# A change to a kernel

A Trainium2 kernel in raw Bass. Each change is traced through the code before it is run; then its result is given, and at the end why.

## The inputs

From the reference program:

~~~python
D_MODEL = 2048
BATCH = 1
SEQ = 512
DEPTH = 1
HEAD_DIM = 128
DN_HEADS = 6
DIL_HEADS = 4
NSA_HEADS = 6
DN_WIDTH = DN_HEADS * HEAD_DIM
DIL_WIDTH = DIL_HEADS * HEAD_DIM
NSA_WIDTH = NSA_HEADS * HEAD_DIM
MIX_WIDTH = DN_WIDTH + DIL_WIDTH + NSA_WIDTH
DN_CONV = 4
DN_CHUNK = 64
DT_MIN = 1e-3
DT_MAX = 1e-1
DIL_PATTERNS = ((128, 1), (512, 4), (2048, 16))
NSA_KV_GROUPS = 2
NSA_Q_PER_KV = NSA_HEADS // NSA_KV_GROUPS
CMP_LEN = 32
CMP_STRIDE = 16
CMP_HIDDEN = 256
SLC_BLOCK = 64
SLC_TOPK = 16
SLC_LOCAL = 2
SLC_Q_BLOCK = 32
WIN = 512
NSA_KV_COLS = 3 * 2 * NSA_KV_GROUPS * HEAD_DIM
NSA_GATE_COLS = 3 * NSA_HEADS
IN_COLS = 3 * DN_WIDTH + DN_WIDTH + 2 * DN_HEADS + 3 * DIL_WIDTH + NSA_WIDTH + NSA_KV_COLS + NSA_GATE_COLS
REL_BUCKETS = 32
REL_MAX_DIST = 2048
N_BIAS_HEADS = DIL_HEADS + NSA_HEADS
D_FF = 5632
FFN_CONV = 3
Q_BLOCK = 128
EPS = 1e-6
NEG = -1e30
kernel_name = 'hybrid_deltanet_dilated_nsa_convffn'
_drawn_inputs = setup_inputs
def setup_inputs(seed: int = 0) -> dict:
    key = jax.random.key(seed)
    ks = jax.random.split(key, 17)
    f32 = jnp.float32
    L = DEPTH
    def nrm(k, shape, scale):
        return jax.random.normal(k, shape, f32) * scale
    dt = jnp.exp(jax.random.uniform(ks[5], (L, DN_HEADS), f32, minval=math.log(DT_MIN), maxval=math.log(DT_MAX)))
    return {
        'x': nrm(ks[0], (BATCH, SEQ, D_MODEL), 1.0),
        'norm1_g': 1.0 + nrm(ks[1], (L, D_MODEL), 0.02),
        'w_in': nrm(ks[2], (L, D_MODEL, IN_COLS), D_MODEL ** -0.5),
        'dn_conv': nrm(ks[3], (L, DN_CONV, 3 * DN_WIDTH), DN_CONV ** -0.5),
        'dn_a_log': jnp.log(jax.random.uniform(ks[4], (L, DN_HEADS), f32, minval=1.0, maxval=16.0)),
        'dn_dt_bias': dt + jnp.log(-jnp.expm1(-dt)),
        'dn_norm_g': 1.0 + nrm(ks[6], (L, HEAD_DIM), 0.02),
        'cmp_pos': nrm(ks[7], (L, 2, CMP_LEN, HEAD_DIM), 0.02),
        'cmp_w1': nrm(ks[8], (L, 2, CMP_LEN * HEAD_DIM, CMP_HIDDEN), (CMP_LEN * HEAD_DIM) ** -0.5),
        'cmp_w2': nrm(ks[9], (L, 2, CMP_HIDDEN, HEAD_DIM), CMP_HIDDEN ** -0.5),
        'w_out': nrm(ks[10], (L, MIX_WIDTH, D_MODEL), MIX_WIDTH ** -0.5),
        'norm2_g': 1.0 + nrm(ks[11], (L, D_MODEL), 0.02),
        'ffn_up': nrm(ks[12], (L, D_MODEL, 2 * D_FF), D_MODEL ** -0.5),
        'ffn_conv': nrm(ks[13], (L, FFN_CONV, 2 * D_FF), FFN_CONV ** -0.5),
        'ffn_down': nrm(ks[14], (L, D_FF, D_MODEL), D_FF ** -0.5),
        'rel_bias': nrm(ks[15], (N_BIAS_HEADS, REL_BUCKETS), 0.2),
        'final_g': 1.0 + nrm(ks[16], (D_MODEL,), 0.02),
    }
def setup_inputs(seed=0):
    import zlib
    import numpy as np
    out = dict(_drawn_inputs(seed))
    spreads = {}
    factors = {'norm1_g': 4.112,
     'dn_norm_g': 7.334,
     'cmp_pos': 64.0,
     'norm2_g': 12.345,
     'final_g': 8.441,
     'rel_bias': 4.345}
    for name, (base, spread) in spreads.items():
        noise = np.random.default_rng([zlib.crc32(name.encode()), seed]).standard_normal(out[name].shape)
        drawn = base * np.exp(spread * noise) if base else spread * noise
        out[name] = jnp.asarray(drawn.astype(out[name].dtype))
    for name, factor in factors.items():
        out[name] = (out[name] * factor).astype(out[name].dtype)
    return out
~~~

## The kernel

This version passes the check below. Parts that the changes do not touch are left out, as marked.

~~~python
import math
from contextlib import ExitStack, contextmanager
from itertools import islice
import numpy as np
import concourse.bass as bass
from concourse import mybir
F32 = mybir.dt.float32
F32R = mybir.dt.float32r
ALU = mybir.AluOpType
ACT = mybir.ActivationFunctionType
AX = mybir.AxisListType
P = 128
SEQ = 512
D_MODEL = 2048
HD = 128
TB = SEQ // P
KT = D_MODEL // P
# ... lines 18 to 23 left out
GT = 4
N_GROUP = FT // GT
CMP_LEN, CMP_STRIDE, CMP_HID = 32, 16, 256
N_CMP = (SEQ - CMP_LEN) // CMP_STRIDE + 1
# ... lines 28 to 32 left out
QW = 512
# ... lines 34 to 37 left out
FFN_UNIT = 4 * DN_H + 3 * DIL_H + 6 * NSA_G + 2 * 4 + NSA_H + KT
# ... lines 39 to 50 left out
    def at(self, k=0, div=1, scale=1):
        v = scale * ((self.n + k) // div)
        return v if self.reg is None else self.reg * (scale * self.per // div) + v
# ... lines 54 to 61 left out
        for c, per, _ in counts:
# ... lines 63 to 68 left out
def program(nc, t):
    with ExitStack() as ctx:
        def sem(name):
            return ctx.enter_context(nc.semaphore(name))
# ... lines 73 to 77 left out
        w_raw = sb(ctx, "w_raw", [P, 2, 4 * QW])
# ... lines 79 to 82 left out
        eps_t = sb(ctx, "eps_t", [P, 1])
        one_t = sb(ctx, "one_t", [P, 1])
        bank = [ctx.enter_context(nc.psum_tensor(f"bank{i}", [P, QW], F32)) for i in range(8)]
        PB, W = bank[:4], bank[4:]
# ... lines 87 to 93 left out
        hi_done = sem("hi_done")
        lo_done = sem("lo_done")
        q_used = sem("q_used")
        pe_q, act_q, dve_q, sp_u = Count(), Count(), Count(), Count()
# ... lines 98 to 157 left out
        def project(pe, pb, kt, tiles=None):
# ... lines 159 to 162 left out
            hi, lo = (h_hi[:, kt, :], h_lo[:, kt, :]) if tiles is None else tiles[kt]
# ... lines 164 to 169 left out
        def filler(pe, units, before=None, first=0, done=0):
# ... lines 171 to 201 left out
        r_root, r_ok = sem("rms_root"), sem("rms_ok")
        with ExitStack() as c1, nc.Block() as block:
# ... lines 204 to 207 left out
            g1_in, const_ready, xh_hi, xh_lo, sq_a, ss_v = (
# ... lines 209 to 211 left out
            def _(sp):
                def x_piece(i):
                    a, e = X_PIECES[i]
                    sp.dma_start(xt[:, a:e, :], t["x_t"][:, a:e, :]).then_inc(x_in[i], 16)
                def first_quarter(i):
                    sp.dma_start(w_raw[:, 0, i * QW:(i + 1) * QW], t["weights"][0, :, i * QW:(i + 1) * QW])\
                        .then_inc(first_in[i], 16)
                x_piece(0)
                sp.dma_start(g1[:], t["g1"]).then_inc(g1_in, 16)
                for i in range(4):
                    first_quarter(i)
                    x_piece(i + 1)
                sp_u.n = 1
                load_unit(sp)
                sp.dma_start(sw[:], t["w_small"]).then_inc(in_small, 16)
                sp.dma_start(bl[:], t["bias_lhs"]).then_inc(bias_in, 16)
                sp.dma_start(oh[:], t["onehot"]).then_inc(bias_in, 16)
                sp.dma_start(cst[:], t["cst"]).then_inc(const_in, 16)
                sp.dma_start(ab[:], t["ab"]).then_inc(in_small, 16)
                load_unit(sp)
                load_unit(sp)
            @block.gpsimd
            def _(pool):
                nc.gpsimd.memset(eps_t[:], EPS).then_inc(const_ready, 1)
                nc.gpsimd.memset(one_t[:], 1.0).then_inc(const_ready, 1)
            @block.scalar
            def _(act):
# ... lines 239 to 262 left out
            def _(dve):
                dve.wait_ge(g1_in, 16)
                for i, (a, e) in enumerate(X_PIECES):
                    for kt in range(a, e):
                        dve.wait_ge(xh_hi, kt + 1)
                        nc.vector.scalar_tensor_tensor(h_lo[:, kt, :], xt[:, kt, :], g1[:, kt:kt + 1],
                                                       h_hi[:, kt, :].bitcast(F32), ALU.mult, ALU.subtract)\
                            .then_inc(xh_lo, 1)
                    if i < 4:
                        split_lo(dve, 1)
                split_lo(dve, 1)
                for c in range(1, 4):
                    split_lo(dve, 1)
                    dve.wait_ge(sq_a, c + 1)
                    if c > 1:
                        dve.wait_ge(ss_v, c - 1)
                    nc.vector.tensor_tensor(sq[:, 0:4, :], sq[:, 0:4, :], sq[:, 4 * c:4 * c + 4, :], ALU.add)\
                        .then_inc(ss_v, 1)
                split_lo(dve, 4)
                dve.wait_ge(r_root, 1)
                nc.vector.reciprocal(r_row[:], r_row[:]).then_inc(r_ok, 1)
            @block.tensor
            def _(pe):
                for u in range(2):
                    for kt in range(KT):
                        if u == 0:
                            pe.wait_ge(xh_lo, kt + 1)
                        project(pe, u, kt)
                pe.wait_ge(const_in, 16)
                pe.wait_ge(ss_v, 3)
                for k in range(4):
                    m = nc.tensor.matmul(W[3][:], ones, sq[:, k, :], start=(k == 0), stop=(k == 3))
                m.then_inc(ss_ps, 1)
                for kt in range(THIRD_EARLY):
                    project(pe, 2, kt)
        with ExitStack() as c2, nc.Block() as block:
# ... lines 299 to 305 left out
            ssq, rms = sb(c2, "dn_ssq", [P, TB]), sb(c2, "dn_rms", [P, TB])
# ... lines 307 to 367 left out
            def small_act(act):
# ... lines 369 to 372 left out
                astep(nc.scalar.activation(eb[:], sk[:, :, 0:DN_H].rearrange("p b h -> p h b"), ACT.Exp,
                                           scale=-1.0))
                astep(nc.scalar.activation(gate[:], sk[:, :, 2 * DN_H:].rearrange("p b c -> p c b"), ACT.Exp,
                                           scale=-1.0))
# ... lines 377 to 701 left out
            def _(sp):
                sp.dma_start(cwa[:], t["dn_conv"]).then_inc(par_in, 16)
                sp.dma_start(ng[:], t["dn_norm"]).then_inc(par_in, 16)
                load_unit(sp)
                sp.wait_ge(rev_sb, 2)
                sp.dma_start(row_d.ap()[:, :], rev[:]).then_inc(stored, 16)
                load_unit(sp)
                for i in range(0, 6, 2):
                    spread_bias(sp, range(i, i + 2))
                    load_unit(sp)
                spread_bias(sp, range(6, DIL_H + NSA_H))
                for h in range(DN_H):
                    load_units(sp, (16 + 16 * min(h + 1, DN_H - 1) + 12 * (h == DN_H - 1) + AHEAD + 3) // 4)
                    if h:
                        store_head(sp, h - 1)
                load_unit(sp)
                store_head(sp, DN_H - 1)
            @block.tensor
            def _(pe):
                fill = filler(pe, 4, first=2, done=THIRD_EARLY)
                fill(KT - THIRD_EARLY)
                small_pe(pe)
                bias_pe(pe)
                fill(4)
                rms_turn_pe(pe)
                small_turn_pe(pe)
                fill(8)
                cumulate_pe(pe)
                fill(1000)
                dn_pe(pe, 0, 4, first=True)
                with repeat(pe, DN_H - 2, (pe_q, 16, "dn_pe quarters")) as i:
                    dn_pe(pe, i + 1, 4)
                dn_pe(pe, DN_H - 1, 3, last=True)
            @block.scalar
            def _(act):
                act.wait_ge(in_small, 32)
                nc.scalar.activation(sw_hi[:], sw[:], ACT.Copy).then_inc(sm_hi, 1)
                silu_part(act, 0)
                small_act(act)
                split_hi(act, 2)
                dn_act(act, 0, 16, False)
                with repeat(act, DN_H - 2, (act_q, 16, "dn_act quarters"), (act_c, TICKS["dn_act"], "dn_act")) as i:
                    dn_act(act, i + 1, 16, False)
                dn_act(act, DN_H - 1, 12, True)
            @block.vector
            def _(dve):
                dve.wait_ge(sm_hi, 1)
                nc.vector.tensor_tensor(sw_lo[:], sw[:], sw_hi[:].bitcast(F32), ALU.subtract).then_inc(sm_lo, 1)
                dve.wait_ge(par_in, 32)
                for _ in conv_steps(dve, 0):
                    pass
                bias_dve(dve)
                small_dve(dve)
                gate_step(dve, 0)
                split_lo(dve, 2)
                nc.vector.memset(S[:], 0.0).then_inc(o_v, 1)
                dn_dve(dve, 0, 16, False, first=True)
                with repeat(dve, DN_H - 2, (dve_q, 16, "dn_dve quarters"), (dve_c, TICKS["dn_dve"], "dn_dve")) as i:
                    dn_dve(dve, i + 1, 16, False)
                dn_dve(dve, DN_H - 1, 12, True)
# ... lines 762 to 774 left out
        def attend_pe(pe, n, k, q, v, lg, PT, out, start, stop, fill, fills, after=None):
# ... lines 776 to 820 left out
        def attend_act(act, n, lg, nm, den, PT, first, split):
# ... lines 822 to 828 left out
            for b in range(TB):
                act.wait_ge(att_m, 4 * n + b + 1)
                nc.scalar.activation(lg[:, b, 0:(b + 1) * P], lg[:, b, 0:(b + 1) * P], ACT.Exp,
                                     bias=nm[:, b:b + 1], accum_out=den[:, b:b + 1]).then_inc(att_e, 1)
# ... lines 833 to 838 left out
        with ExitStack() as c3, nc.Block() as block:
# ... lines 840 to 871 left out
            def dil_dve(dve, n):
# ... lines 873 to 877 left out
                def bias(a, e):
# ... lines 879 to 888 left out
            def _(sp):
                load_table(sp, tab, range(DIL_H), TW_DIL)
                for n in range(DIL_H):
                    load_units(sp, (Q3 + 12 * (n + 1) + AHEAD + 3) // 4)
                    sp.wait_ge(ob_v, n + 1)
                    sp.dma_start(mix_d[DN_H + n, :, :], ob[0][:]).then_inc(stored, 16)
            @block.tensor
            def _(pe):
                with repeat(pe, DIL_H // 2, (pe_q, 24, "dil_pe quarters")) as i:
                    dil_pe(pe, 2 * i)
                    dil_pe(pe, 2 * i + 1)
            @block.scalar
            def _(act):
                with repeat(act, DIL_H // 2, (act_q, 24, "dil_act quarters")) as i:
                    dil_act(act, 2 * i)
                    dil_act(act, 2 * i + 1)
            @block.vector
            def _(dve):
                take_qk(dve, 0)
                for n in range(DIL_H):
                    dil_dve(dve, n)
# ... lines 910 to 941 left out
        with ExitStack() as c4, nc.Block() as block:
# ... lines 943 to 1054 left out
            def nsa_act(act, r, last):
# ... lines 1056 to 1070 left out
                def exps(t):
                    b = t % TB
                    act.wait_ge(att_m, 4 * n0 + t + 1)
                    nc.scalar.activation(lg[:, b, 0:(b + 1) * P], lg[:, b, 0:(b + 1) * P], ACT.Exp,
                                         bias=nm[:, b:b + 1], accum_out=den[:, b:b + 1]).then_inc(att_e, 1)
# ... lines 1076 to 1101 left out
            def take_q(dve, r):
                for g in range(NSA_G):
                    dve.wait_ge(q_used, Q_HEAD + 8 * r - 4 * (1 - g))
                    nc.vector.scalar_tensor_tensor(qs[g][:], PB[g][:], SCALE, r_row[:], ALU.mult, ALU.mult).then_inc(q_ev, 1)
# ... lines 1106 to 1109 left out
            def nsa_dve(dve, r, last):
# ... lines 1111 to 1115 left out
                def bias_of(g):
                    hd = NSA_R * g + r
                    def bias(a, e, s=1):
# ... lines 1119 to 1167 left out
                for g in range(NSA_G):
                    dve.wait_ge(att_o, N4 + 4 * r + 2 * g + 2)
                    nc.vector.tensor_copy(ob[g][:], PB[2 + g][:]).then_inc(o_v4, 1)
                dve.wait_ge(o_v4, 2 * r + 2)
            @block.sync
            def _(sp):
# ... lines 1174 to 1179 left out
                sp.wait_ge(q_used, Q_HEAD - 4)
                load_table(sp, tab, range(DIL_H, DIL_H + NSA_H), TW_NSA)
                for r in range(NSA_R):
                    load_units(sp, (Q_HEAD + 8 * min(r + 1, NSA_R - 1) + AHEAD + 3) // 4 + (r == NSA_R - 1))
                    if r == NSA_R - 1:
                        sp.wait_ge(q_used, Q_HEAD + 8 * r)
# ... lines 1186 to 1196 left out
            def _(pe):
# ... lines 1198 to 1204 left out
                def mlp_quarter(i, q):
                    s = pe_q.n % RING
                    pe.wait_ge(lo_done, pe_q.at(1))
# ... lines 1208 to 1213 left out
                    m.then_inc(q_used, 1)
# ... lines 1215 to 1263 left out
            def _(act):
                split_hi(act, 4)
                for n, (kind, u) in enumerate(KV_ORDER):
                    if kind == "unit" and u in V_UNITS:
                        act.wait_ge(q_used, unit_end(u))
                        if u in V_UNITS[2:]:
                            act.wait_ge(kv_tr, V_UNITS.index(u) - 1)
                        nc.scalar.activation(KV_DST[u], PB[u % 4][:], ACT.Copy).then_inc(v_ev, 1)
                    if kind == "mlp" and u % MLP == MLP - 1:
                        act.wait_ge(q_used, Q4 + 4 * (n + 1))
# ... lines 1274 to 1280 left out
                    if kind == "unit" and u in BLOCKS_AT:
                        i = BLOCKS_AT.index(u)
                        act.wait_ge(cb_v, i + 1)
                        nc.scalar.activation(cb_hi[i], cb, ACT.Copy).then_inc(cb_a, 1)
# ... lines 1285 to 1289 left out
            def _(dve):
# ... lines 1291 to 1295 left out
                def blocks(i):
                    for g in range(NSA_G):
                        for a in range(2):
                            src = lg[:, 2 * i + g, CMP_STRIDE * a:CMP_STRIDE * (a + N_CMP)]\
                                .rearrange("p (c l) -> p c l", l=CMP_STRIDE)
                            dst = cb[:, CMP_STRIDE * a:CMP_STRIDE * (a + 1), g * N_CMP:(g + 1) * N_CMP]\
# ... lines 1302 to 1308 left out
                def blocks_lo(i):
                    dve.wait_ge(cb_a, i + 1)
                    nc.vector.tensor_tensor(cb_lo[i], cb, cb_hi[i].bitcast(F32), ALU.subtract).then_inc(cb_l, 1)
                    dve.wait_ge(cb_l, i + 1)
                def take_unit(u):
                    dve.wait_ge(q_used, unit_end(u))
                    nc.vector.tensor_tensor(KV_DST[u], PB[u % 4][:], r_row[:], ALU.mult).then_inc(kx_ev, 1)
# ... lines 1316 to 1353 left out
        CG = D_MODEL // QW
        HALF = SEQ // 2
        FAR, FARQ = 4, 4 * FFN_UNIT
        STEPQ, N_STEP = 18, CG * (N_GROUP - 1)
        c5 = ctx.enter_context(ExitStack())
        x1 = sb(c5, "x1_t", [P, KT, SEQ])
        f_hi, f_lo = sb(c5, "w_hi_far", [P, FAR, QW], F32R), sb(c5, "w_lo_far", [P, FAR, QW], F32R)
# ... lines 1361 to 1363 left out
        g2, fg = sb(c5, "n2_g", [P, KT]), sb(c5, "fin_g", [P, KT])
        fwg = sb(c5, "ffn_wg", [P, 2, 6 * GT])
        p5, ones_f = sb(c5, "ffn_p5", [P, HALF]), sb(c5, "ffn_ones", [P, P])
# ... lines 1367 to 1381 left out
        ssq, sq = ob
        xr_in, g2_in, wo_free, h2_a, h2_v, sq_a, ss_v = (
            sem(n) for n in ("xr_in", "n2_g_in", "wo_free", "h2_a", "h2_v", "x1_sq", "x1_ss"))
        Q5 = Q_HEAD + 8 * (NSA_R - 1)
        def far_hi(act, src):
            if act_q.n >= FARQ + FAR:
                act.wait_ge(q_used, act_q.at(1 - FAR))
            nc.scalar.activation(f_hi[:, act_q.n % FAR, :], src, ACT.Copy).then_inc(hi_done, 1)
            act_q.n += 1
        def far_lo(dve, src):
            dve.wait_ge(hi_done, dve_q.at(1))
            s = dve_q.n % FAR
            nc.vector.tensor_tensor(f_lo[:, s, :], src, f_hi[:, s, :].bitcast(F32), ALU.subtract).then_inc(lo_done, 1)
            dve_q.n += 1
        def unit_hi(act, n=1):
            for _ in range(n):
                act.wait_ge(raw_in[(act_q.n // 4) % 2], act_q.at(8, div=8, scale=16))
# ... lines 1399 to 1402 left out
        def h2_high(act, d):
            nc.scalar.activation(h2(d, 0), pair3(x1[:, d, :]), ACT.Copy, scale=g2[:, d:d + 1]).then_inc(h2_a, 1)
        def h2_low(dve, d):
            dve.wait_ge(h2_a, d + 1)
            nc.vector.scalar_tensor_tensor(h2(d, 1), pair3(x1[:, d, :]), g2[:, d:d + 1], h2(d, 0).bitcast(F32),
                                           ALU.mult, ALU.subtract).then_inc(h2_v, 1)
        def square(act, d):
            act.wait_ge(ss_v, d + 1)
            nc.scalar.activation(sq[:], x1[:, d, :], ACT.Square).then_inc(sq_a, 1)
        def add_square(dve, d):
            dve.wait_ge(sq_a, d + 1)
            dve.wait_ge(ss_v, d + 1)
            nc.vector.tensor_tensor(ssq[:], ssq[:], sq[:], ALU.add).then_inc(ss_v, 1)
        def residual(dve, d):
            dve.wait_ge(q_used, Q5 + (4 * (d + 1) if d > 1 else 10 + d))
            nc.vector.tensor_tensor(x1[:, d, :], x1[:, d, :], PB[d % 4][:], ALU.add).then_inc(wo_free, 1)
            dve.wait_ge(wo_free, 4 + d + 1)
        with nc.Block() as block:
            @block.sync
            def _(sp):
                for c in range(CG):
                    sp.dma_start(x1[:, 4 * c:4 * c + 4, :], t["x_t"][:, 4 * c:4 * c + 4, :]).then_inc(xr_in, 16)
                sp.dma_start(g2[:], t["g2"]).then_inc(g2_in, 16)
                sp.dma_start(fg[:], t["final_g"]).then_inc(g2_in, 16)
                sp.dma_start(fwg[:], t["ffn_conv"][:, 0:2, :]).then_inc(g2_in, 16)
                load_units(sp, FFN_UNIT)
                load_unit(sp)
            @block.tensor
            def _(pe):
                for u, kt in WO_FRONT[len(WO_EARLY):]:
                    pe.wait_ge(m_lo, len(MIX_EARLY) if kt < MIX_LATE[0] else KT)
                    project(pe, u, kt, MIX)
                for d in range(3, KT):
                    pe.wait_ge(wo_free, d + 1)
                    for kt in range(KT):
                        project(pe, d % 4, kt, MIX)
            @block.scalar
            def _(act):
                for i in range(len(MIX_EARLY), KT):
                    mix_hi(act, i)
                for d in range(KT):
                    if d < KT - 2:
                        split_hi(act, 4 if d != 1 else 0)
                    elif d == KT - 2:
                        unit_hi(act, FAR)
                    if d < KT - 1:
                        act.wait_ge(wo_free, 4 + d + 1)
                        square(act, d)
                act.wait_ge(g2_in, 48)
                act.wait_ge(lo_done, FARQ)
                for d in range(H2A):
                    h2_high(act, d)
            @block.vector
            def _(dve):
                dve.sem_inc(wo_free, 4)
                for i in range(len(MIX_EARLY), KT):
                    mix_lo(dve, i)
                dve.wait_ge(m_lo, KT)
                nc.vector.memset(ssq[:], 0.0).then_inc(ss_v, 1)
                for d in range(KT):
                    if d < KT - 2:
                        split_lo(dve, 4 if d != 1 else 0)
                    elif d == KT - 2:
                        unit_lo(dve, FAR)
                    if d == 0:
                        dve.wait_ge(xr_in, 64)
                    if d < KT - 1:
                        residual(dve, d)
                        add_square(dve, d)
                dve.wait_ge(g2_in, 48)
                for d in range(H2A):
                    h2_low(dve, d)
        Q7 = Q5 + 16 * CG
        assert Q7 == FARQ
        QS = Q7 + 8 * GT
        QF = QS + STEPQ * N_STEP
        class Step:
            def __init__(self, k):
                self.k = k
            def at(self, mult, off):
                return mult * self.k + off
            def group(self):
                return self.k // CG + 1
# ... lines 1486 to 1493 left out
        LAST = (piece(BX11, 0), piece(BX11, 1), piece(BX12, 0), piece(BX12, 1),
# ... lines 1495 to 1497 left out
        with ExitStack() as c7, nc.Block() as block:
# ... lines 1499 to 1501 left out
            UG1_LOW, UV1_LOW, UV0_LOW = flat[:, 1:6:4, :], flat[:, 3:6:2, :], flat[:, 2:5:2, :]
            us = (ug, uv)
            r2 = r_row
            (sc_v, conv_v7, tap_a, silu7, prod_v, gh_a, gl_v, dn_free, dn_ps, taps_in, s_v, cp_a, c_v, t_hi, t_lo) = (
                sem(f"ffn_{n}") for n in ("scaled conv tap silu prod g_hi g_lo down_free down_ps taps_in "
                                          "sums copied corner t_hi t_lo").split())
# ... lines 1508 to 1518 stand in the diff
                        pe.wait_ge(wo_free, 4 + KT - 4 + u + 1)
                    else:
                        pe.wait_ge(sc_v, u - 3)
                    for kt in range(KT):
                        s = pe_q.n % FAR
                        if u == 0:
                            pe.wait_ge(h2_v, kt + 1)
                        if kt % 4 == 0:
                            pe.wait_ge(lo_done, pe_q.at(1))
                        k = slice(kt % 4 * P, (kt % 4 + 1) * P)
                        for n, (w, part) in enumerate(((f_hi, 0), (f_lo, 0), (f_hi, 1))):
                            m = nc.tensor.matmul(pair3(PB[u % 4][:]), w[:, s, k], h2(kt, part),
                                                 start=(kt == 0 and n == 0), stop=(kt == KT - 1 and n == 2))
                        if kt % 4 == 3:
                            m.then_inc(q_used, 1)
                            pe_q.n += 1
                    if u == 0:
                        pe.wait_ge(ss_v, KT + 1)
                        nc.tensor.matmul(W[0][:], ones_f[:], ssq[:], start=True, stop=True).then_inc(rms_ps, 1)
            def product_pe(pe, bank, moving, wide, fresh, done):
                both, main = bank[:], bank[:, 0:HALF]
                for half in range(2):
                    s = pe_q.n % FAR
                    pe.wait_ge(lo_done, pe_q.at(1))
                    for kt in range(4):
                        w_h, w_l = (w[:, s, kt * P:(kt + 1) * P] for w in (f_hi, f_lo))
# ... lines 1545 to 1553 left out
                    m.then_inc(q_used, 1)
                    pe_q.n += 1
            def down_quarter_pe(pe, st, group, kt):
                s = pe_q.n % FAR
                pe.wait_ge(lo_done, pe_q.at(1))
                if st.k % CG == 0:
                    pe.wait_ge(gl_v, st.at(1, kt + 1))
                x = g_tile(group, kt)
                for b in range(4):
                    if kt == 0:
                        pe.wait_ge(dn_free, st.at(4, b + 1))
                    for n, (w, part) in enumerate(((f_hi, 0), (f_lo, 0), (f_hi, 1))):
                        m = nc.tensor.matmul(W[b][:], w[:, s, b * P:(b + 1) * P], x[:, part, :],
# ... lines 1567 to 1597 stand in the diff
                pe.wait_ge(cp_a, st.at(5, 1))
                product_pe(pe, A, Y11, False, True, False)
                pe.wait_ge(c_v, st.at(3, 1))
                product_pe(pe, Bk, Y21, True, True, True)
                down_quarter_pe(pe, st, down, 0)
                pe.wait_ge(cp_a, st.at(5, 7))
                product_pe(pe, A, T2, True, False, False)
# ... lines 1605 to 1616 left out
            def tap_of(group, v, k, j):
                n = (v * 3 + k) * GT + j
                return fwg[:, group % 2, n:n + 1]
            def tap(act, v, group, j):
                nc.scalar.activation((cg, cv)[v], us[v], ACT.Copy, scale=tap_of(group, v, 2, j)).then_inc(tap_a, 1)
            def step_hi(act, st, j):
# ... lines 1623 to 1644 left out
                elif n == 16:
                    act.wait_ge(in_x22, st.at(16, IN0 + one))
                far_hi(act, SOURCES[n])
            LAST_READY = {4: (in_x21, 1), 6: (in_x22, 1), 8: (in_da, 1), 9: (in_db, 1), 10: (in_x11, 2), 12: (in_x12, 2),
                          14: (in_x21, 2)}
            def last_hi(act, n):
                if n in LAST_READY:
# ... lines 1652 to 1658 stand in the diff
                nc.scalar.activation(dst, src, ACT.Copy).then_inc(cp_a, 1)
            def step_act(act, st):
                A, C = PB[st.k % 2], PB[3]
                up, j = st.k // CG + 1, st.k % CG
                pup, pj = (up, j - 1) if j else (up - 1, GT - 1)
                def q(n):
                    return st.at(STEPQ, QS + n)
                step_hi(act, st, 4)
                step_hi(act, st, 5)
                act.wait_ge(q_used, q(2))
                copy_out(act, ug[:, 0:HALF], A[:, 0:HALF])
# ... lines 1670 to 1674 left out
                act.wait_ge(q_used, q(7))
# ... lines 1676 to 1678 left out
                act.wait_ge(q_used, q(9))
                act.wait_ge(c_v, st.at(3, 3))
                copy_out(act, p5[:], C[:, 0:HALF])
                act.wait_ge(prod_v, st.at(1, 4))
                nc.scalar.activation(g_tile(pup, pj)[:, 0, :], cg, ACT.Copy).then_inc(gh_a, 1)
# ... lines 1684 to 1688 left out
                act.wait_ge(gl_v, st.at(1, 4))
# ... lines 1690 to 1692 left out
                act.wait_ge(q_used, q(15))
# ... lines 1694 to 1699 left out
                act.wait_ge(q_used, q(18))
                copy_out(act, UV0_LOW, halves(A))
            def step_lo(dve, j):
                far_lo(dve, SOURCES[j % STEPQ])
            def scale_up(dve, v):
                nc.vector.tensor_tensor(us[v], us[v], r2[:], ALU.mult).then_inc(sc_v, 1)
            def conv_up(dve, v, done, group, j):
                dst, u = (cg, cv)[v], us[v]
                dve.wait_ge(sc_v, done)
                dve.wait_ge(tap_a, done)
                link(dve, nc.vector.scalar_tensor_tensor(dst[:, 1:SEQ], u[:, 0:SEQ - 1], tap_of(group, v, 1, j),
                                                         dst[:, 1:SEQ], ALU.mult, ALU.add))
                nc.vector.scalar_tensor_tensor(dst[:, 2:SEQ], u[:, 0:SEQ - 2], tap_of(group, v, 0, j),
                                               dst[:, 2:SEQ], ALU.mult, ALU.add).then_inc(conv_v7, 1)
# ... lines 1714 to 1717 left out
            def gate_lo(dve, n, group, j):
# ... lines 1719 to 1721 left out
                nc.vector.tensor_tensor(x[:, 1, :], cg, x[:, 0, :].bitcast(F32), ALU.subtract).then_inc(gl_v, 1)
            def down_add(dve, st, b):
                d = 4 * (st.k % CG) + b
                dve.wait_ge(q_used, st.at(STEPQ, QS + 16))
                dve.wait_ge(dn_free, st.at(4, 4 + b))
                nc.vector.tensor_tensor(x1[:, d, :], x1[:, d, :], W[b][:], ALU.add).then_inc(dn_free, 1)
            def first_sum(dve, st):
                dve.wait_ge(in_x21, st.at(16, IN0 + 16))
                dve.wait_ge(in_x22, st.at(16, IN0 + 16))
                nc.vector.tensor_tensor(BX21, BX21, BX22, ALU.add).then_inc(s_v, 1)
            def second_sum(dve, st):
                dve.wait_ge(s_v, st.at(4, 1))
                dve.wait_ge(in_x11, st.at(16, IN0 + 16))
                dve.wait_ge(lo_done, st.at(STEPQ, QS + 2))
                nc.vector.tensor_tensor(BX11, BX21, BX11, ALU.subtract).then_inc(s_v, 1)
            def fourth_sum(dve, st):
                dve.wait_ge(s_v, st.at(4, 2))
                dve.wait_ge(lo_done, st.at(STEPQ, QS + 4))
                nc.vector.tensor_tensor(BX12, BX12, BX11, ALU.subtract).then_inc(s_v, 1)
            def third_sum(dve, st):
                dve.wait_ge(lo_done, st.at(STEPQ, QS + 9))
                nc.vector.tensor_tensor(BX21, BX22, BX11, ALU.subtract).then_inc(s_v, 1)
            def added(dve, dst, src):
                link(dve, nc.vector.tensor_tensor(dst, dst, src, ALU.add))
            def corner(dve, dst, src):
                nc.vector.tensor_tensor(dst, dst, src, ALU.add).then_inc(c_v, 1)
            def step_dve(dve, st, nxt, before=True):
# ... lines 1749 to 1751 left out
                def add(b):
# ... lines 1753 to 1776 left out
                dve.wait_ge(q_used, st.at(STEPQ, QS + 4))
# ... lines 1778 to 1789 left out
                dve.wait_ge(q_used, st.at(STEPQ, QS + 12))
# ... lines 1791 to 1817 left out
            def t_high(act, T, a, src):
                nc.scalar.activation(y[:, T[a], :, 0, :], src, ACT.Copy).then_inc(t_hi, 1)
            def t_low(dve, T, a, src):
                dve.wait_ge(t_hi, 2 * T_ORDER[T] + a + 1)
                nc.vector.tensor_tensor(y[:, T[a], :, 1, :], src, y[:, T[a], :, 0, :].bitcast(F32), ALU.subtract).then_inc(t_lo, 1)
# ... lines 1823 to 1825 left out
            def t1_raw(dve, k):
                dve.wait_ge(h2_a, KT + k + 1)
                t_raw(dve, k, HALF, t1f[:, k // 4, k % 4, 1, :], t2f[:, k // 4, k % 4, 0, :])
            def t2_raw(dve, k):
                dve.wait_ge(h2_v, KT + k + 1)
                t_raw(dve, 8 + k, HALF, t2f[:, k // 4, k % 4, 1, :], t1f[:, k // 4, k % 4, 1, :])
# ... lines 1832 to 1834 left out
            def t3_raw(dve, k):
                dve.wait_ge(h2_a, KT + 8 + k + 1)
                t_raw(dve, 8 + k, HALF, t3f[:, k // 4, k % 4, :], t3f[:, k // 4, k % 4, :])
            @block.sync
            def _(sp):
                load_units(sp, FFN_UNIT + 2 * GT)
                src = t["ffn"]
                def load(dst, row, a, n, signal):
                    s = src[row, :, a * QW:(a + n) * QW] if isinstance(row, int) else \
                        src[bass.ds(row, 1), :, a * QW:(a + n) * QW].rearrange("u p n -> p (u n)")
                    sp.dma_start(dst, s).then_inc(signal, 16)
                load(piece(BD, 0), 0, 8, 1, in_da)
                load(piece(BD, 1), 0, 9, 1, in_db)
                sp.wait_ge(lo_done, QS - 4)
                load(BX11, 0, 0, 2, in_x11)
                load(BX12, 0, 2, 2, in_x12)
                sp.wait_ge(lo_done, QS)
                load(BX21, 0, 4, 2, in_x21)
                load(BX22, 0, 6, 2, in_x22)
                for s in range(N_STEP):
                    def split(n):
                        sp.wait_ge(lo_done, s * STEPQ + (QS + n))
                    split(5)
# ... lines 1858 to 1860 left out
                    if s % CG == 1 and s // CG + 2 < N_GROUP:
                        group = s // CG + 2
                        sp.wait_ge(conv_v7, 8 * (group - 1))
                        sp.dma_start(fwg[:, group % 2, :], t["ffn_conv"][:, group, :]).then_inc(taps_in, 16)
                    split(10)
                    load(piece(BD, 1), s, 11, 1, in_db)
                    split(12)
                    load(BX12, s + 1, 2, 2, in_x12)
                    split(13)
                    load(piece(BD, 0), s + 1, 8, 1, in_da)
                    split(15)
                    load(BX21, s + 1, 4, 2, in_x21)
                    split(16)
                    load(piece(BD, 1), s + 1, 9, 1, in_db)
                    split(18)
                    load(BX22, s + 1, 6, 2, in_x22)
                sp.wait_ge(lo_done, QF + 2)
                load(BX11, N_STEP, 10, 2, in_x11)
                sp.wait_ge(lo_done, QF + 4)
# ... lines 1880 to 1888 stand in the diff
                first_up_pe(pe)
# ... lines 1890 to 1904 stand in the diff
                    .then_inc(h2_a, 1)
            def t3_first(act, k):
                nc.scalar.activation(t3f[:, k // 4, k % 4, :], x1[:, k, HALF:], ACT.Copy, scale=g2[:, k:k + 1])\
                    .then_inc(h2_a, 1)
            def between_act(act, j, half, n):
                if (j, half) == (0, 1):
                    t1_first(act, 2 * n)
# ... lines 1912 to 1940 left out
            @block.scalar
            def _(act):
# ... lines 1943 to 1946 left out
                for j in range(GT):
# ... lines 1948 to 1950 left out
                    if j == 0:
                        act.wait_ge(rms_ps, 1)
                        nc.scalar.activation(r2[:], W[0][:], ACT.Sqrt, bias=eps_t[:], scale=1.0 / D_MODEL).then_inc(rms_root, 1)
                    else:
                        act.wait_ge(gl_v, j)
                    act.wait_ge(sc_v, 2 * j + 1)
                    tap(act, 0, 0, j)
                    for n in range(4):
                        if j < GT - 1:
# ... lines 1960 to 1965 left out
                    if j < GT - 1:
# ... lines 1967 to 1969 left out
                        nc.scalar.activation(g_tile(0, j)[:, 0, :], cg, ACT.Copy).then_inc(gh_a, 1)
                act.wait_ge(q_used, QS)
                act.wait_ge(cp_a, 5)
                copy_out(act, uv, PB[3][:])
                act.wait_ge(h2_v, KT + 32)
                for a in range(2):
                    t_high(act, T3, a, t3f[:, a])
# ... lines 1977 to 2008 stand in the diff
                for d in range(H2A, KT):
                    h2_low(dve, d)
                add_square(dve, KT - 1)
                for j in range(GT):
                    for n in range(4):
                        unit_lo(dve, 1)
                        between_dve(dve, j, 0, n)
                    if j == 0:
                        dve.wait_ge(rms_root, 1)
                        nc.vector.reciprocal(r2[:], r2[:]).then_inc(rms_ok, 1)
                        dve.wait_ge(rms_ok, 1)
                    dve.wait_ge(q_used, Q7 + 8 * j + 4)
                    nc.vector.tensor_tensor(ug, PB[2 * (j % 2)][:], r2[:], ALU.mult).then_inc(sc_v, 1)
                    conv_up(dve, 0, 2 * j + 1, 0, j)
                    if j < GT - 1:
# ... lines 2024 to 2026 left out
                        dve.wait_ge(q_used, Q7 + 8 * j + 8)
                        nc.vector.tensor_tensor(uv, PB[2 * (j % 2) + 1][:], r2[:], ALU.mult).then_inc(sc_v, 1)
# ... lines 2029 to 2039 left out
                dve.wait_ge(cp_a, 6)
                dve.sem_inc(c_v, 2)
                for k in range(N_STEP):
                    step_dve(dve, Step(k), Step(k + 1) if k < N_STEP - 1 else None, k > 0)
                st = Step(N_STEP)
                dve.wait_ge(cp_a, st.at(5, 6))
# ... lines 2046 to 2079 stand in the diff
    nf = np.maximum(n, 1).astype(np.float32)
    large = exact + (np.log(nf / np.float32(exact)) / np.float32(math.log(REL_MAX / exact))
                     * np.float32(BUCKETS - exact)).astype(np.int32)
    return np.where(n < exact, n, np.minimum(large, BUCKETS - 1))
def constant_tiles():
    i, j = np.arange(P)[:, None], np.arange(P)[None, :]
    def level(b):
# ... lines 2087 to 2094 left out
    for n, b in enumerate(LEVELS):
# ... lines 2096 to 2106 left out
def stream(w_in, cmp_w1, w_out, ffn_up, ffn_down):
# ... lines 2108 to 2116 left out
    for h in range(DN_H):
        for part in range(4):
            columns(w_in, part * dn_w + h * HD)
    for h in range(DIL_H):
        for part in range(3):
            columns(w_in, dil0 + part * dil_w + h * HD)
# ... lines 2123 to 2131 left out
    for u, part in enumerate(parts):
# ... lines 2133 to 2204 left out
~~~

## The check

Each version is built for the chip and then run in the instruction-level simulator with its race detector on. The run must end, and the outputs must be finite and agree with the reference within bounds. A version can fail by a data race, a semaphore race, a deadlock, NaN or inf, wrong values, a read of memory that it has not written, or a refusal by the build. The simulator fills memory that was never written with NaN and refuses most reads of bytes that still belong to an earlier tile. The race detector takes semaphore waits and drains, with what follows from them, as order. Queue order serves between TensorE's matmuls and transposes, except in the row-tile case below; on another engine it does not order a compute instruction's write after an earlier compute instruction's read, whatever the distance. It also counts as data races, when nothing orders them, two engines on one PSUM bank and 32-partition quadrant, reads included; two matmuls from different row tiles of one tiling mode into one bank and quadrant; and two Pool instructions in which different Q7 cores both read or both write the same 16 partitions, the cores being counted from each operand's start partition. A wait on an engine's compute instruction covers its earlier compute instructions. Most reads of SBUF or PSUM bytes last written under another tensor's name are refused, padding included.

## Change 1, to the kernel above

~~~diff
--- before.py
+++ after.py
@@ -1508,11 +1508,23 @@
             in_x11, in_x12, in_x21, in_x22, in_da, in_db = block_in
             IN0 = 16
             SQ_SUMMED, SQ_SLOTS = KT - 4, 8
-            OUT_PIECES = (*((d, d + 2) for d in range(0, KT - 2, 2)), (KT - 2, KT - 1), (KT - 1, KT))
-            def fin_square(d):
+            FIN_N = 2 * KT
+            OUT_PIECES = (*((0, d, d + 4) for d in range(0, KT, 4)), *((1, d, d + 2) for d in range(0, KT - 2, 2)),
+                          (1, KT - 2, KT - 1), (1, KT - 1, KT))
+            COLS = (slice(0, HALF), slice(HALF, SEQ))
+            FIRST_HALF = (*((c, kt) for c in range(2) for kt in range(GT - 1)), (0, GT - 1), (1, GT - 1),
+                          *((c, kt) for c in range(2, CG) for kt in range(GT)))
+            LAST_DONE = (*(FIRST_HALF.index((c, GT - 1)) + 1 for c in range(CG)), *(16 + GT * (c + 1) for c in range(CG)))
+            def fin_square(h, d):
                 k = d % SQ_SLOTS
-                return w_raw[:, k // 4, k % 4 * SEQ:(k % 4 + 1) * SEQ]
-            rms_ps, rms_root, rms_ok, fin_v, out_s = (sem(f"rms_{n}") for n in "sum_ps root2 ok2 scaled out".split())
+                return w_raw[:, k // 4, k % 4 * SEQ + h * HALF:k % 4 * SEQ + (h + 1) * HALF]
+            rms_ps, rms_root, rms_ok, fin_v, ss_p, out_s = (
+                sem(f"rms_{n}") for n in "sum_ps root2 ok2 scaled sum_p out".split())
+            def last_weights(q):
+                if q < FAR:
+                    return f_hi[:, (QF + q) % FAR, :], f_lo[:, (QF + q) % FAR, :]
+                a, k = (q - FAR) // 2, 2 * ((q - FAR) % 2)
+                return tuple(y[:, a, k + part].rearrange("p h n -> p (h n)") for part in range(2))
             def first_up_pe(pe):
                 for u in range(2 * GT):
                     if u < 4:
@@ -1567,31 +1579,32 @@
                                              start=(kt == 0 and n == 0), stop=(kt == GT - 1 and n == 2))
                 m.then_inc(q_used, 1)
                 pe_q.n += 1
-            def last_bank(c, b):
-                return PB[(0, 2, 3, 1)[b]] if c % 2 == 0 else W[b]
-            def last_quarter_pe(pe, c, kt):
-                s = pe_q.n % FAR
-                pe.wait_ge(lo_done, pe_q.at(1))
-                if c == 0:
-                    pe.wait_ge(gl_v, N_STEP + kt + 1)
+            def last_bank(n, b):
+                return (PB[(0, 2, 3, 1)[b]] if n % 2 == 0 else W[b])[:, 0:HALF]
+            def last_quarter_pe(pe, h, c, kt):
+                n, q = CG * h + c, GT * c + kt
+                if h == 0:
+                    pe.wait_ge(lo_done, QF + q + 1)
+                    if c == 0:
+                        pe.wait_ge(gl_v, N_STEP + kt + 1)
+                hi, lo = last_weights(q)
                 x = g_tile(N_GROUP - 1, kt)
                 for b in range(4):
                     if kt == 0:
-                        if c:
-                            pe.wait_ge(dn_free, 4 * N_STEP + 4 * (c - 1) + b + 1)
+                        if n:
+                            pe.wait_ge(dn_free, 4 * N_STEP + 4 * (n - 1) + b + 1)
                         elif b == 0:
                             pe.wait_ge(cp_a, 6 + 5 * (N_STEP - 1))
                         elif b < 3:
                             pe.wait_ge(c_v, 3 * N_STEP + b)
                         else:
                             pe.wait_ge(cp_a, 6 + 5 * N_STEP)
-                    for n, (w, part) in enumerate(((f_hi, 0), (f_lo, 0), (f_hi, 1))):
-                        m = nc.tensor.matmul(last_bank(c, b)[:], w[:, s, b * P:(b + 1) * P], x[:, part, :],
-                                             start=(kt == 0 and n == 0), stop=(kt == GT - 1 and n == 2))
+                    for i, (w, part) in enumerate(((hi, 0), (lo, 0), (hi, 1))):
+                        m = nc.tensor.matmul(last_bank(n, b), w[:, b * P:(b + 1) * P], x[:, part, COLS[h]],
+                                             start=(kt == 0 and i == 0), stop=(kt == GT - 1 and i == 2))
                     if kt == GT - 1 and b < 3:
                         m.then_inc(dn_ps, 1)
                 m.then_inc(q_used, 1)
-                pe_q.n += 1
             def step_pe(pe, st):
                 A, Bk, C = PB[st.k % 2], PB[2], PB[3]
                 down = st.k // CG
@@ -1652,7 +1665,13 @@
                     signal, times = LAST_READY[n]
                     per_step = 2 if signal in (in_da, in_db) else 1
                     act.wait_ge(signal, IN0 + 16 * (per_step * N_STEP + times))
-                far_hi(act, LAST[n])
+                if n == FAR:
+                    act.wait_ge(q_used, QF - 2)
+                nc.scalar.activation(last_weights(n)[0], LAST[n], ACT.Copy).then_inc(hi_done, 1)
+            def last_lo(dve, n):
+                dve.wait_ge(hi_done, QF + n + 1)
+                hi, lo = last_weights(n)
+                nc.vector.tensor_tensor(lo, LAST[n], hi.bitcast(F32), ALU.subtract).then_inc(lo_done, 1)
             def halves(bank):
                 return bank[:].rearrange("p (h n) -> p h n", h=2)
             def copy_out(act, dst, src):
@@ -1880,9 +1899,9 @@
                 load(BX12, N_STEP + 1, 0, 2, in_x12)
                 sp.wait_ge(lo_done, QF + 6)
                 load(BX21, N_STEP + 1, 2, 2, in_x21)
-                for a, e in OUT_PIECES:
-                    sp.wait_ge(fin_v, e)
-                    sp.dma_start(t["out"][:, a:e, :], x1[:, a:e, :]).then_inc(out_s, 16)
+                for h, a, e in OUT_PIECES:
+                    sp.wait_ge(fin_v, KT * h + e)
+                    sp.dma_start(t["out"][:, a:e, COLS[h]], x1[:, a:e, COLS[h]]).then_inc(out_s, 16)
                 sp.wait_ge(out_s, 16 * len(OUT_PIECES))
             @block.tensor
             def _(pe):
@@ -1890,15 +1909,22 @@
                 pe.wait_ge(t_lo, 6)
                 for k in range(N_STEP):
                     step_pe(pe, Step(k))
+                for c, kt in FIRST_HALF:
+                    last_quarter_pe(pe, 0, c, kt)
+                root = PB[0][:, HALF:]
                 for c in range(CG):
                     for kt in range(GT):
+                        if (c, kt) == (1, 2):
+                            pe.wait_ge(ss_p, KT)
+                            nc.tensor.matmul(root, ones_f[:], ssq[:, COLS[0]], start=True, stop=True).then_inc(rms_ps, 1)
                         if (c, kt) == (CG - 1, GT - 1):
-                            pe.wait_ge(ss_v, KT + 1 + SQ_SUMMED)
-                            nc.tensor.matmul(PB[0][:], ones_f[:], ssq[:], start=True, stop=False)
-                        last_quarter_pe(pe, c, kt)
+                            pe.wait_ge(ss_p, KT + SQ_SUMMED)
+                            pe.wait_ge(rms_root, 2)
+                            nc.tensor.matmul(root, ones_f[:], ssq[:, COLS[1]], start=True, stop=False)
+                        last_quarter_pe(pe, 1, c, kt)
                 for d in range(SQ_SUMMED, KT):
-                    pe.wait_ge(sq_a, KT + d + 1)
-                    m = nc.tensor.matmul(PB[0][:], ones_f[:], fin_square(d), start=False, stop=(d == KT - 1))
+                    pe.wait_ge(sq_a, 2 * KT + d + 1)
+                    m = nc.tensor.matmul(root, ones_f[:], fin_square(1, d), start=False, stop=(d == KT - 1))
                 m.then_inc(rms_ps, 1)
             def t1_first(act, k):
                 nc.scalar.activation(t2f[:, k // 4, k % 4, 0, :], x1[:, k, 0:HALF], ACT.Copy, scale=g2[:, k:k + 1])\
@@ -1977,32 +2003,61 @@
                 for k in range(N_STEP):
                     step_act(act, Step(k))
                 st = Step(N_STEP)
+                last_hi(act, 4)
+                last_hi(act, 5)
                 act.wait_ge(sc_v, st.at(2, 8))
                 tap(act, 1, N_GROUP - 1, GT - 1)
-                last_hi(act, 4)
+                last_hi(act, 6)
+                last_hi(act, 7)
                 act.wait_ge(prod_v, st.at(1, 4))
                 nc.scalar.activation(g_tile(N_GROUP - 1, GT - 1)[:, 0, :], cg, ACT.Copy).then_inc(gh_a, 1)
-                for n in range(5, 8):
+                for n in range(8, 16):
                     last_hi(act, n)
-                for d in range(KT):
-                    if d % 4 == 0 and 0 < d < KT - 4:
-                        for n in range(d + 4, d + 8):
-                            last_hi(act, n)
-                    act.wait_ge(dn_free, 4 + 4 * N_STEP + d + 1)
+                def root(h):
+                    act.wait_ge(rms_ps, 2 + h)
+                    nc.scalar.activation(r2[:, COLS[h]], PB[0][:, HALF:], ACT.Sqrt, bias=eps_t[:], scale=1.0 / D_MODEL)\
+                        .then_inc(rms_root, 1)
+                for i in range(FIN_N):
+                    h, d = i // KT, i % KT
+                    if i == KT + 4:
+                        root(0)
+                    act.wait_ge(dn_free, 4 + 4 * N_STEP + i + 1)
                     if d >= SQ_SLOTS:
-                        act.wait_ge(ss_v, KT + 1 + d - SQ_SLOTS + 1)
-                    nc.scalar.activation(fin_square(d), x1[:, d, :], ACT.Square).then_inc(sq_a, 1)
-                act.wait_ge(rms_ps, 2)
-                nc.scalar.activation(r2[:], PB[0][:], ACT.Sqrt, bias=eps_t[:], scale=1.0 / D_MODEL).then_inc(rms_root, 1)
-            def square_sum(dve, d):
-                dve.wait_ge(sq_a, KT + d + 1)
-                if d:
-                    dve.wait_ge(ss_v, KT + 1 + d)
-                    nc.vector.tensor_tensor(ssq[:], ssq[:], fin_square(d), ALU.add).then_inc(ss_v, 1)
-                else:
-                    nc.vector.tensor_copy(ssq[:], fin_square(d)).then_inc(ss_v, 1)
+                        act.wait_ge(ss_p, i - SQ_SLOTS + 1)
+                    nc.scalar.activation(fin_square(h, d), x1[:, d, COLS[h]], ACT.Square).then_inc(sq_a, 1)
+                root(1)
+            @block.gpsimd
+            def _(pool):
+                pool.wait_ge(gl_v, N_STEP + GT)
+                for i in range(KT + SQ_SUMMED):
+                    h, d = i // KT, i % KT
+                    if d == 0:
+                        continue
+                    dst = ssq[:, COLS[h]]
+                    pool.wait_ge(sq_a, KT + i + 1)
+                    if d > 1:
+                        pool.wait_ge(ss_p, i)
+                    other = fin_square(h, 0) if d == 1 else dst
+                    nc.gpsimd.tensor_tensor(dst, other, fin_square(h, d), ALU.add).then_inc(ss_p, 2 if d == 1 else 1)
             @block.vector
             def _(dve):
+                def last_add(dve, h, c):
+                    n = CG * h + c
+                    for b in range(4):
+                        if b < 3:
+                            dve.wait_ge(dn_ps, 3 * n + b + 1)
+                        else:
+                            dve.wait_ge(q_used, QF + LAST_DONE[n])
+                        dve.wait_ge(dn_free, 4 + 4 * N_STEP + 4 * n + b)
+                        dst = x1[:, 4 * c + b, COLS[h]]
+                        nc.vector.tensor_tensor(dst, dst, last_bank(n, b), ALU.add).then_inc(dn_free, 1)
+                def recip(dve, h):
+                    dve.wait_ge(rms_root, 2 + h)
+                    nc.vector.reciprocal(r2[:, COLS[h]], r2[:, COLS[h]]).then_inc(rms_ok, 1)
+                    dve.wait_ge(rms_ok, 2 + h)
+                def scale(dve, h, d):
+                    x = x1[:, d, COLS[h]]
+                    nc.vector.scalar_tensor_tensor(x, x, fg[:, d:d + 1], r2[:, COLS[h]], ALU.mult, ALU.mult).then_inc(fin_v, 1)
                 dve.sem_inc(dn_free, 4)
                 link(dve, nc.vector.memset(ones_f[:], 1.0))
                 residual(dve, KT - 1)
@@ -2046,34 +2101,31 @@
                 dve.wait_ge(c_v, st.at(3, 3))
                 added(dve, uv, low)
                 scale_up(dve, 1)
+                last_lo(dve, 4)
                 conv_up(dve, 1, st.at(2, 8), N_GROUP - 1, GT - 1)
                 product_gate(dve, st.at(1, 4))
-                far_lo(dve, LAST[4])
+                last_lo(dve, 5)
                 gate_lo(dve, st.at(1, 4), N_GROUP - 1, GT - 1)
-                for n in range(5, 8):
-                    far_lo(dve, LAST[n])
-                for c in range(CG):
-                    if 0 < c < CG - 1:
-                        for n in range(4):
-                            far_lo(dve, LAST[4 * c + 4 + n])
-                    for b in range(4):
-                        if b < 3:
-                            dve.wait_ge(dn_ps, 3 * c + b + 1)
-                        else:
-                            dve.wait_ge(q_used, QF + 4 * (c + 1))
-                        dve.wait_ge(dn_free, 4 + 4 * N_STEP + 4 * c + b)
-                        dst = x1[:, 4 * c + b, :]
-                        nc.vector.tensor_tensor(dst, dst, last_bank(c, b)[:], ALU.add).then_inc(dn_free, 1)
-                        if 0 < 4 * c + b < SQ_SUMMED:
-                            square_sum(dve, 4 * c + b - 1)
-                    if c == CG - 2:
-                        square_sum(dve, SQ_SUMMED - 1)
-                dve.wait_ge(rms_root, 2)
-                nc.vector.reciprocal(r2[:], r2[:]).then_inc(rms_ok, 1)
-                dve.wait_ge(rms_ok, 2)
+                for n in range(6, 10):
+                    last_lo(dve, n)
+                last_add(dve, 0, 0)
+                last_lo(dve, 10)
+                last_lo(dve, 11)
+                last_add(dve, 0, 1)
+                for n in range(12, 16):
+                    last_lo(dve, n)
+                last_add(dve, 0, 2)
+                last_add(dve, 0, 3)
+                last_add(dve, 1, 0)
+                recip(dve, 0)
+                last_add(dve, 1, 1)
+                for c in range(2, CG):
+                    for d in range(8 * (c - 2), 8 * (c - 1)):
+                        scale(dve, 0, d)
+                    last_add(dve, 1, c)
+                recip(dve, 1)
                 for d in range(KT):
-                    nc.vector.scalar_tensor_tensor(x1[:, d, :], x1[:, d, :], fg[:, d:d + 1], r2[:], ALU.mult, ALU.mult)\
-                        .then_inc(fin_v, 1)
+                    scale(dve, 1, d)
 def rel_bucket(dist):
     exact = BUCKETS // 2
     n = np.maximum(dist, 0)
~~~

### Trace

**1. The diff, hunk by hunk.**
- Constants: `FIN_N = 32`; `OUT_PIECES` carry a half; `COLS` splits 512 columns into two 256-column halves; `FIRST_HALF` reorders quarters; `fin_square(h, d)` takes half a `w_raw` slot; new semaphore `ss_p`; `last_weights(q)` puts quarters 4 to 15 in `y`.
- `last_bank`/`last_quarter_pe`: n = 4h + c runs 0 to 7; even n uses `PB[0,2,3,1]`, odd n uses `W`, columns 0:256.
- `last_hi`/`last_lo`: explicit slots, `hi_done`, `lo_done`.
- SP: output stores by half, on `fin_v`.
- PE: two rms sums into `root = PB[0][:, HALF:]`, on `ss_p`, `rms_root`, `sq_a`.
- ACT: 32 half squares, `root(0)` before i = 20, `root(1)` last.
- Pool: new stream that sums squares into `ssq`.
- DVE: `last_add`, `recip`, `scale`, and the new order.

**2. Weights in `y`.** For q = 4, a = 0, k = 0; for q = 15, a = 5, k = 2. Blocks k + part run 0 to 3, each 2 x 256 = 512 columns, so 12 quarters take 24 separate blocks. Could the last product still read `y` when `last_hi(4)` writes, given the wait is only `QF - 2`? The last `step_act` ends behind `act.wait_ge(q_used, q(18))`, which is 18(N-1) + QS + 18 = QF, earlier on the same queue. Every product quarter is finished by then.

**3. `hi_done`/`lo_done` values.** `last_hi(n)` brings `hi_done` to QF+n+1, which `last_lo(n)` awaits. PE awaits `lo_done` QF+q+1. The order is (0,0..2), (1,0..2), (0,3), (1,3), then the rest. (1,2) reads `g_tile` 2 after (0,2) awaited `gl_v` N+3, and (1,3) follows (0,3). The second half reads weights awaited in the first.

**4. Can the reorder deadlock?** `LAST_DONE` is 7, 8, 12, 16, 20, 24, 28, 32. `last_add(0,0)` needs QF+7, so lo quarters 4 to 6; DVE has issued through 9. `last_add(0,1)` needs QF+8, lo quarter 7. `last_add(0,2)` needs quarters up to 11, issued. `dn_ps` reaches 3n+b+1 because n = 0 finishes before n = 1. SP's load at `lo_done` QF+6 follows `last_lo(5)`, and `last_hi(14)` needs only that. No cycle here.

**5. Squares over `w_raw`.** The layout of the block buffers is left out. By the old order, squares 0..3 came after lo quarters 4 to 7 and squares 4..7 after quarters 8 to 11. Now `last_add(0,0)` follows `last_lo(9)` and `last_add(0,1)` follows `last_lo(11)`, so each square is at least as late. The second half writes the other 256 columns of the same slots.

**6. Pool sums.** i = 1 adds squares 0 and 1 and raises `ss_p` by 2, to 2; i = 2 waits 2, gives 3; i = 15 gives 16 = KT. i = 17 gives 18, i = 27 gives 28 = KT + 12. Slot reuse: i = 8 waits 1, met only at 2, after slot 0 was read; i = 9 waits 2; i = 24 waits 17, met at 18; i = 31 waits 24, after i = 23. `ssq` was read by PE for the first rms sum, and `pool.wait_ge(gl_v, N_STEP + GT)` comes after that through `rms_ps`, `rms_root` and DVE's later work. All operands are SBUF and start at partition 0, so each Q7 core keeps its own partitions. The Trainium skill's main page says compute semaphores increment by 1; whether an increment of 2 is refused is not shown, so it remains a small risk.

**7. `dn_free` values.** `last_add(n, b)` waits 4+4N+4n+b and leaves 4N+4n+b+5. PE for n, b waits 4N+4(n-1)+b+1, which is exactly the add of n-2 on the same bank. n = 5 thus waits for 4N+17..4N+20, the adds of n = 3. n = 6 waits for 4N+21..4N+24, the adds of n = 4. This protects the banks for the down products alone; `root` is an extra user of `PB[0]`.

**8. Root 0 against the DVE read of n = 4.** At (1,2) of the second half, PE has passed `dn_free` 4N+20 at most. It then waits `ss_p` 16. That comes from Pool i = 15, which waits `sq_a` KT+16, from ACT square i = 15, which waits `dn_free` 4N+20: the last add of n = 3. Does anything order the add of n = 4, b = 0? That add does `nc.vector.tensor_tensor(dst, dst, last_bank(n, b), ALU.add)` with `PB[0][:, 0:256]`, and leaves `dn_free` at 4N+21. No wait of PE before the root matmul reaches 4N+21. DVE's `dn_ps` 13 wait orders it only after PE's n = 4 product, not before the root write. So PE writes `PB[0][:, 256:512]` while DVE may read `PB[0][:, 0:256]`. Both cover 128 partitions, the same bank and all quadrants. The Trainium skill's PSUM page says disjoint columns of one bank and quadrant still collide. The old rms matmul waited for `ss_v` KT+1+12, raised by DVE after the n-2 adds on that bank; moving the sums to Pool and the matmul to (1,2) dropped that link.

**9. ACT's read of root 0 against n = 6.** `root(0)` reads `PB[0][:, HALF:]` after `rms_ps` 2. PE goes on through (1,2), (1,3), then (2,0), where n = 6, b = 0 writes `PB[0][:, 0:256]` after `dn_free` 4N+21. That is the n = 4 add, and DVE's `recip(dve, 0)` comes after all of those adds. PE awaits `rms_root` 2 only at (3,3). Nothing orders ACT's read before this write: a second unordered pair on the same bank.

**10. Accumulation bits and root 1.** The root 0 start clears bits of `PB[0]` after n = 4 is complete, and data stays. n = 6 finishes before root 1 starts. Root 1 waits `ss_p` 28, from square i = 27, which needs `dn_free` 4N+32, past the n = 6 adds (4N+29..32). `rms_root` 2 also covers ACT's first read there. Root 1 is ordered.

**11. Outputs.** `scale(0, d)` follows `rms_root` 2, past all first-half squares; `scale(1, d)` follows `rms_root` 3. `fin_v` reaches 16 after half 0, so `KT * h + e` matches. `recip(0)` sees no cycle: root 0 needs only n = 3 adds and ACT gets there with n = 4 adds.

**12. Weighing.** The values and slot reuse hold, and no cycle appears. Two pairs on `PB[0]` lack any semaphore path: root 0's matmul with DVE's n = 4 add, and ACT's root read with PE's n = 6 matmul. The detector judges by order, not luck of timing, so a PSUM bank race is the expected first failure. A refused increment of 2 is the lesser alternative.

Verdict before the run: it fails with a data race (chance of passing: 6 in 100).

### Result

The version failed with a data race.

~~~text
PsumBankConflict: PSUM bank conflict (core 0): PE WRITE(bank0) and the earlier DVE READ(bank0) both use PSUM bank 0, partitions 0-31, and nothing orders them: the earlier instruction is DVE instruction #2936 and engine PE is only synchronized with DVE instructions through #2935.
Prior Instruction I-25627 : DVE TensorTensor wait:S[ffn_down_free]>=180 out=[dt.float32@x1_t_set+256:[[8192, 128], [1, 256]]] in=[dt.float32@x1_t_set+256:[[8192, 128], [1, 256]], dt.float32@bank0_set:[[512, 128], [1, 256]]] op=AluOpType.add  update:S[ffn_down_free]++1
Current Instruction I-18205 :  PE Matmult wait:S[rms_sum_p]>=16 out=[dt.float32@bank0_set+256:[[512, 128], [1, 256]]] in=[dt.float32@head_out0_set:[[512, 128], [1, 256]], dt.float32@ffn_ones_set:[[128, 128], [1, 128]]] start_tensor_calc=True stop_tensor_calc=True tile_size=(128, 128) tile_position=(0, 0)  update:S[rms_sum_ps]++1
~~~

## Trying a fix

Step 8 found this fault: `PB[0]` is bank0, DVE #2936 waiting `ffn_down_free` 180 is the n = 4, b = 0 add, and PE's matmul waits only `rms_sum_p` 16. It needs `dn_free` 181. Step 9's pair needs `rms_root` 2 before n = 6 starts.

~~~diff
--- before.py
+++ after.py
@@ -1917,5 +1917,8 @@
                         if (c, kt) == (1, 2):
                             pe.wait_ge(ss_p, KT)
+                            pe.wait_ge(dn_free, 4 + 4 * N_STEP + 4 * CG + 1)
                             nc.tensor.matmul(root, ones_f[:], ssq[:, COLS[0]], start=True, stop=True).then_inc(rms_ps, 1)
+                        if (c, kt) == (2, 0):
+                            pe.wait_ge(rms_root, 2)
                         if (c, kt) == (CG - 1, GT - 1):
                             pe.wait_ge(ss_p, KT + SQ_SUMMED)
~~~

With `N_STEP` 40 the new count is 181, the value left by the very add named. That add needs only finished n = 4 products, so no cycle arises. `root(0)` needs n = 4 adds and the first root matmul, both before n = 6, so the second wait also ends. Root 1 is already ordered. Remaining risks are Pool's increments of `ss_p` across halves, where i = 17 does not wait for i = 15, and lines left out. These are smaller than the case for passing. Chance of passing: 86 in 100.

The patched version passed the check.

The run confirms the version passes with both waits, not on a chip. The patch cures the pair; the `rms_root` wait at (2, 0), not tested alone, fits step 9 and makes the one at (3, 3) redundant. PE gives up running into these two points ahead of DVE and ACT. "That add needs only finished n = 4 products" is false: it also waits for `dn_free` 180, which the n = 3 adds supply, so no cycle follows.

## Why change 1 failed

The deciding rule is that two engines on one PSUM bank and quadrant need an order between them, even at disjoint columns; the check and the Trainium skill's PSUM page both give it. Before the change, the rms matmul waited for a `ss_v` count that DVE raised after its c = 2 adds had read `PB[0]`, and ACT read the sum after the last matmul.

A run on a chip can also go wrong when the accesses overlap: that page reports an error status and wrong data for TensorE writes against VectorE reads.

The trace in hindsight. The verdict was right, and step 8 decided it.

One phrase in step 8 is false: that the `ss_v` count awaited by the old rms matmul was "raised by DVE after the n-2 adds on that bank". The matmul stood in c = 3, and `square_sum(dve, SQ_SUMMED - 1)` followed the c = 2 adds, one group back.

Step 9's second fault was never reported by a run; the patched version closes it with the `rms_root` wait. The pass also settles step 6's doubt about the increment of 2, for the build and the simulator only. Step 5 rested on a left-out buffer layout.

To carry over. When a scratch result is placed in unused columns of a PSUM bank, check the order per bank and quadrant: the new matmul must be ordered against every access of another engine there, whatever the column, and the scratch result's reader must be ordered against every later matmul there, before it or after it.
